# A change to a kernel

A Trainium2 kernel in raw Bass. Each change is traced through the code before it is run; then its result is given, and at the end why.

## The inputs

From the reference program:

~~~python
D_MODEL = 1024
BATCH = 1
SEQ = 256
DEPTH = 1
CHUNK = 64
D_MIX = D_MODEL
D_CONV = D_MIX // 2
CONV_K = 3
D_SSM = D_MIX - D_CONV
SSM_HEADDIM = 64
SSM_HEADS = D_SSM // SSM_HEADDIM
SSM_GROUPS = 2
SSM_STATE = 128
SSM_CONV_K = 4
D_XBC = D_SSM + 2 * SSM_GROUPS * SSM_STATE
D_IN_PROJ = 3 * D_CONV + D_SSM + D_XBC + SSM_HEADS
N_EXPERTS = 64
TOP_K = 8
N_EXPERT_GROUPS = 8
TOPK_GROUPS = 4
D_EXPERT = 256
D_SHARED = 256
ROUTED_SCALE = 2.5
EPS = 1e-6
kernel_name = "hybrid_conv_ssd_moe_adaln_block"
_drawn_inputs = setup_inputs
def setup_inputs(seed: int = 0) -> dict:
    key = jax.random.key(seed)
    ks = iter(jax.random.split(key, 32))
    L = DEPTH
    def nrm(shape, scale):
        return jax.random.normal(next(ks), shape, jnp.float32) * scale
    x = nrm((BATCH, SEQ, D_MODEL), 1.0)
    c = nrm((BATCH, D_MODEL), 1.0)
    w_ada = nrm((L, D_MODEL, 6 * D_MODEL), 0.5 * D_MODEL ** -0.5)
    b_ada = nrm((L, 6 * D_MODEL), 0.02)
    norm_mix_g = 1.0 + nrm((L, D_MODEL), 0.02)
    w_in = nrm((L, D_MODEL, D_IN_PROJ), D_MODEL ** -0.5)
    conv_a_w = nrm((L, CONV_K, D_CONV), CONV_K ** -0.5)
    ssm_conv_w = nrm((L, SSM_CONV_K, D_XBC), SSM_CONV_K ** -0.5)
    ssm_conv_b = nrm((L, D_XBC), 0.02)
    dt0 = jnp.exp(jax.random.uniform(next(ks), (L, SSM_HEADS), jnp.float32, math.log(1e-3), math.log(1e-1)))
    ssm_dt_bias = dt0 + jnp.log(-jnp.expm1(-dt0))
    ssm_a_log = jnp.log(jax.random.uniform(next(ks), (L, SSM_HEADS), jnp.float32, 1.0, 16.0))
    ssm_d = 1.0 + nrm((L, SSM_HEADS), 0.1)
    ssm_norm_g = 1.0 + nrm((L, D_SSM), 0.02)
    w_out = nrm((L, D_MIX, D_MODEL), D_MIX ** -0.5)
    norm_ffn_g = 1.0 + nrm((L, D_MODEL), 0.02)
    w_router = nrm((L, D_MODEL, N_EXPERTS), D_MODEL ** -0.5)
    router_bias = nrm((L, N_EXPERTS), 0.01)
    we_gate = nrm((L, N_EXPERTS, D_MODEL, D_EXPERT), D_MODEL ** -0.5)
    we_up = nrm((L, N_EXPERTS, D_MODEL, D_EXPERT), D_MODEL ** -0.5)
    we_down = nrm((L, N_EXPERTS, D_EXPERT, D_MODEL), D_EXPERT ** -0.5)
    ws_gate = nrm((L, D_MODEL, D_SHARED), D_MODEL ** -0.5)
    ws_up = nrm((L, D_MODEL, D_SHARED), D_MODEL ** -0.5)
    ws_down = nrm((L, D_SHARED, D_MODEL), D_SHARED ** -0.5)
    norm_final_g = 1.0 + nrm((D_MODEL,), 0.02)
    return {"x": x, "c": c, "w_ada": w_ada, "b_ada": b_ada, "norm_mix_g": norm_mix_g,
            "w_in": w_in, "conv_a_w": conv_a_w, "ssm_conv_w": ssm_conv_w, "ssm_conv_b": ssm_conv_b,
            "ssm_dt_bias": ssm_dt_bias, "ssm_a_log": ssm_a_log, "ssm_d": ssm_d, "ssm_norm_g": ssm_norm_g,
            "w_out": w_out, "norm_ffn_g": norm_ffn_g, "w_router": w_router, "router_bias": router_bias,
            "we_gate": we_gate, "we_up": we_up, "we_down": we_down,
            "ws_gate": ws_gate, "ws_up": ws_up, "ws_down": ws_down, "norm_final_g": norm_final_g}
def setup_inputs(seed=0):
    import zlib
    import numpy as np
    out = dict(_drawn_inputs(seed))
    spreads = {}
    factors = {}
    for name, (base, spread) in spreads.items():
        noise = np.random.default_rng([zlib.crc32(name.encode()), seed]).standard_normal(out[name].shape)
        drawn = base * np.exp(spread * noise) if base else spread * noise
        out[name] = __import__('jax').numpy.asarray(drawn.astype(out[name].dtype))
    for name, factor in factors.items():
        out[name] = (out[name] * factor).astype(out[name].dtype)
    return out
~~~

## The kernel

This version passes the check below. Parts that the changes do not touch are left out, as marked.

~~~python
from contextlib import ExitStack
import concourse.bass as bass
from concourse import mybir
P = 128
F32 = mybir.dt.float32
BF16 = mybir.dt.bfloat16
F32R = mybir.dt.float32r
U32 = mybir.dt.uint32
ALU = mybir.AluOpType
ACT = mybir.ActivationFunctionType
AX = mybir.AxisListType
D = 1024
KD = D // P
TT = 2
TOK = TT * P
DC = 512
DS = 512
NH = 8
# ... lines 19 to 31 left out
FT = FE // P
ROUTED_SCALE = 2.5
NSLOT = 5
PIECE = 768
LASTP = 776
SLOTW = KD * LASTP
GU = 2 * KD * FE
FIXED = 1
# ... lines 40 to 45 left out
UNIT_OF = [i for i, unit in enumerate(UNITS) for _ in unit]
FIRST_POS = [UNIT_OF.index(i) for i in range(len(UNITS))]
N_EXP = {WIDE: 1, NARROW: 1, PAIR: 2}
ROWS = {WIDE: 128, NARROW: 64, PAIR: 32}
EXPERTS = []
for p, kind in enumerate(KIND):
    if p < 2 * FIXED and kind == WIDE:
        EXPERTS.append([p // 2])
    else:
        first = max([FIXED - 1] + [q for qs in EXPERTS for q in qs]) + 1
# ... lines 56 to 62 stand in the diff
NWIDE = KIND.count(WIDE) - FIXED
NNARROW = KIND.count(NARROW)
KIND_OF = [KIND[p] for p in POS_OF]
# ... lines 66 to 79 stand in the diff
OUT_ORDER = [4, 5, 6, 7, 2, 3, 0, 1]
ORDER = [21, 22, 23, 18, 19, 20, 16, 17, 12, 13, 14, 15, 8, 9, 10, 11, 6, 7, 4, 5, 2, 3, 0, 1]
CONVS = [5, 6, 7, 2, 3, 4, 0, 1]
# ... lines 83 to 94 stand in the diff
    with ExitStack() as ctx:
        def sb(name, shape, dt=F32):
            return ctx.enter_context(nc.sbuf_tensor(name, shape, dt))
        def sem(name):
            return ctx.enter_context(nc.semaphore(name))
        ring = sb("ring", [P, NSLOT - 1, SLOTW])
        X = sb("X", [P, TT, D])
        hT_at = nc.sbuf_base
        hT = sb("hT", [P, KD, TOK])
        MOD = sb("MOD", [P, 6 * D])
# ... lines 105 to 109 left out
        ident = sb("ident", [P, P])
# ... lines 111 to 119 left out
        COL = sb("COL", [P, R_END])
        ccol = sb("ccol", [P, KD])
# ... lines 122 to 127 left out
        AB1 = sb("AB1", [P, 2 * KD])
# ... lines 129 to 148 left out
        PS = ctx.enter_context(nc.psum_tensor("PS", [P, 8, 512], F32))
# ... lines 150 to 161 left out
        prm = DTX[0:R_END, 0, 0:P]
        Ef = part(3 * NH * P)
        E = Ef.rearrange("p (h v n) -> p v h n", v=3, h=NH)
        YC = part(KD * TOK).rearrange("p (b n) -> p b n", b=KD)
        CBT = part(3 * NG * P).rearrange("p (v g n) -> p v g n", v=3, g=NG)
        XN = YC.rearrange("p b n -> p (b n)").rearrange("p (t n) -> p t n", t=TT)
        T1 = Ef[:, 0:2 * D].rearrange("p (t n) -> p t n", t=TT)
# ... lines 169 to 176 stand in the diff
        o[0] = 2 * TT * D
        SG = part(2 * FE).rearrange("p (b n) -> p b n", b=2)
        HID = part(2 * FE).rearrange("p (b n) -> p b n", b=2)
        HTT = part(2 * FE).rearrange("p (b n) -> p b n", b=2)
        y_at = arena_at + 4 * o[0]
        o[0] += 2 * D
# ... lines 183 to 212 left out
        capb = XTf[:, 2 * D:2 * D + P]
        loaded = [sem(f"loaded{s}") for s in range(NSLOT)]
        gu_loaded = [sem(f"gu_loaded{s}") for s in range(NSLOT)]
        down_loaded = [sem(f"down_loaded{s}") for s in range(NSLOT)]
        x_in = sem("x_in")
# ... lines 218 to 224 stand in the diff
        small_in = sem("small_in")
        params_in = sem("params_in")
        gains_in = sem("gains_in")
        mod_zero = sem("mod_zero")
        consts = sem("consts")
# ... lines 230 to 235 left out
        xnT_ready = sem("xnT_ready")
        prm_ps = sem("prm_ps")
        col_ready = sem("col_ready")
        ada_acc = sem("ada_acc")
        modcol_ps = sem("modcol_ps")
        modrow_ps = sem("modrow_ps")
        modrow_ready = sem("modrow_ready")
        h1_ready = sem("h1_ready")
        h1_odd = sem("h1_odd")
        ab1_ready = sem("ab1_ready")
        dtrow_ps = sem("dtrow_ps")
        dtrow_ready = sem("dtrow_ready")
# ... lines 248 to 257 left out
        proj_mm = sem("proj_mm")
        proj_evac = sem("proj_evac")
# ... lines 260 to 344 left out
        def bank(b):
            return PS[:, b, :]
# ... lines 347 to 352 stand in the diff
            return ring4[:] if s == NSLOT - 1 else ring[:, s, :]
        def gu_w(s):
            return slot_mem(s)[:, 0:GU].rearrange("p (a k n) -> p a k n", a=2, k=KD)
        def down_w(s):
            return slot_mem(s)[:, GU:GU + FT * D].rearrange("p (c n) -> p c n", c=FT)
        def gu_cols(w, k, c=None):
            cols = w[:, :, k, :].rearrange("p a (n c) -> p a c n", c=FT)
            return cols if c is None else cols[:, :, c, :]
        def parts_before(p):
            return sum(2 if kind == WIDE else 1 for kind in KIND[:p])
        def unit_cols(i):
            first, where = 0, {}
# ... lines 365 to 368 left out
            return where, first
        def cols_of(p):
            where, _ = unit_cols(UNIT_OF[p])
            return where[EXPERTS[p][0]][0], where[EXPERTS[p][-1]][1]
        def gather_steps(p):
            i, place = UNIT_OF[p], p - FIRST_POS[UNIT_OF[p]]
            steps = max(1, len(UNITS[i]) - 1)
            if i + 1 == len(UNITS) or place >= steps:
                return [], []
# ... lines 378 to 383 stand in the diff
            return sum(q >= FIXED for p in range(NPOS) if UNIT_OF[p] <= i for q in EXPERTS[p])
        def of_unit(i):
# ... lines 386 to 388 left out
        def y_part(y, p, h):
            c0 = 512 * (halves(p) - 1 - h)
            return y[:, c0:c0 + 512]
        @block.sync
        def _(sp):
            def load_gate_up(s, wg, wu, done):
                sp.dma_start(slot_mem(s)[:, 0:GU // 2], wg.rearrange("(p k) n -> p (k n)", p=P)).then_inc(done, 16)
                sp.dma_start(slot_mem(s)[:, GU // 2:GU], wu.rearrange("(p k) n -> p (k n)", p=P)).then_inc(done, 16)
# ... lines 397 to 426 stand in the diff
                    sp.dma_start(ring[:, s, 0:(k1 - k0) * D].rearrange("p (k n) -> p k n", n=D),
                                 w_out[0, k0 * P:k1 * P, :].rearrange("(k p) n -> p k n", p=P)
                                 ).then_inc(loaded[s], 16)
                else:
                    user[s] = (sy_ps, TT)
                    load_gate_up(s, ws_gate[0], ws_up[0], loaded[s])
                    load_down(s, ws_down[0], loaded[s])
            def expert(q):
                return sp.value_load(order[0:1, q - FIXED:q - FIXED + 1], min_val=0, max_val=NE - 1)
            for q in range(FIXED):
                s = SLOT[q]
                sp.wait_ge(*user[s])
                load_gate_up(s, we_gate[0, q], we_up[0, q], gu_loaded[s])
                load_down(s, we_down[0, q], down_loaded[s])
            sp.wait_ge(order_ready, 2)
            before = None
            for q in range(FIXED, NE):
                s = SLOT[q]
                e = expert(q)
                if q >= NSLOT:
                    sp.wait_ge(gu_done, POS_OF[PROC[q - NSLOT]] + 1)
                elif s == NSLOT - 1:
                    sp.wait_ge(h2_ready, TT)
                    sp.wait_ge(sgu_ps, TT)
                else:
                    sp.wait_ge(*user[s])
                load_gate_up(s, we_gate[0, e], we_up[0, e], gu_loaded[s])
                if before is not None:
                    if q - 1 >= NSLOT:
                        sp.wait_ge(down_ps, parts_before(POS_OF[PROC[q - 1 - NSLOT]] + 1))
                    load_down(SLOT[q - 1], we_down[0, before], down_loaded[SLOT[q - 1]])
                before = e
            sp.wait_ge(down_ps, parts_before(POS_OF[PROC[NE - 1 - NSLOT]] + 1))
            load_down(SLOT[NE - 1], we_down[0, before], down_loaded[SLOT[NE - 1]])
            over = sp.value_load(oflag[0:1, 0:1], min_val=0, max_val=1)
            with sp.If(over > 0):
                for r in range(2):
                    with sp.Fori(0, NE) as e:
                        sp.wait_ge(more_done, e + (NE * r + 1))
                        load_gate_up(0, we_gate[0, e], we_up[0, e], more_loaded)
                        load_down(0, we_down[0, e], more_loaded)
            with sp.Else():
                sp.nop()
            for t in range(TT):
                sp.wait_ge(out_ready, t + 1)
                sp.dma_start(out[0, t * P:(t + 1) * P, :], X[:, t, :]).then_inc(stored, 16)
            sp.wait_ge(stored, 16 * TT)
        @block.gpsimd
        def _(pool):
            count = [0]
            def link(ins):
# ... lines 478 to 487 stand in the diff
            link(pool.memset(onesb[:], 1.0))
            link(pool.affine_select(out=trib[:], in_=onesb[:], compare_op=ALU.is_ge, fill=0.0, base=-1,
# ... lines 490 to 495 left out
            link(pool.iota(tokid[:], pattern=[[P, TT]], base=-TOK, channel_multiplier=1,
# ... lines 497 to 502 left out
            pool.memset(CC, 0.0).then_inc(consts, 1)
# ... lines 504 to 545 left out
        def _(act):
            count = [0]
            def link(ins):
                count[0] += 1
                ins.then_inc(act_step, 1)
                act.wait_ge(act_step, count[0])
# ... lines 552 to 554 left out
            act.dma_start(prm[R_NG:R_NM, :], ssm_norm_g[0].rearrange("(b q) -> b q", q=P)).then_inc(params_in, 16)
            act.dma_start(prm[R_NM:R_END, :], norm_mix_g[0].rearrange("(b q) -> b q", q=P)).then_inc(params_in, 16)
            act.dma_start(hrow[:, 0, :], ssm_dt_bias[0].partition_broadcast(P)).then_inc(small_in, 16)
            act.dma_start(hrow[:, 1, :], ssm_a_log[0].partition_broadcast(P)).then_inc(small_in, 16)
            for half in range(2):
                act.dma_start(dskip[HD * half:HD * half + HD, :],
                              ssm_d[0].rearrange("(b q) -> q b", q=2)[half].partition_broadcast(HD),
                              allow_slow_non_contiguous=True).then_inc(small_in, 16)
# ... lines 563 to 572 stand in the diff
            act.wait_ge(ms_ready, 1)
            act.activation(small[:, 4:6], small[:, 2:4], ACT.Sqrt).then_inc(std_ready, 1)
            act.wait_ge(rstd_ready, 1)
            act.wait_ge(ss_ready, TT)
            for t in range(TT):
                act.activation(XN[:, t, :], X[:, t, :], ACT.Copy, scale=small[:, 6 + t:7 + t]).then_inc(xn_ready, 1)
            act.wait_ge(prm_ps, 1)
            act.copy(COL[:], PS[:, 7, 0:R_END]).then_inc(col_ready, 1)
# ... lines 581 to 591 stand in the diff
            def exp_step(n, dst, src):
                act.wait_ge(exp_in, n)
                act.activation(dst, src, ACT.Exp).then_inc(exp_out, 1)
# ... lines 595 to 598 left out
            def silu_conv(b):
                nconv[0] += 1
                act.wait_ge(conv_ready, nconv[0])
                act.activation(XC[:, b, :], XC[:, b, :], ACT.Silu,
                               bias=COL[:, R_CB + b:R_CB + b + 1]).then_inc(xbc_ready, 1)
            act.wait_ge(consts, 1)
            for q, m in enumerate(ORDER):
# ... lines 606 to 612 stand in the diff
                    act.activation(SZ[:, m - 12, :], src, ACT.Silu).then_inc(proj_evac, 1)
                elif m >= 8:
                    act.copy(CU[:, m - 8, :], src).then_inc(proj_evac, 1)
                elif m >= 4:
                    act.copy(CC[:, m - 4, CK - 1:CK - 1 + TOK], src).then_inc(proj_evac, 1)
                else:
                    act.copy(CB[:, m, :], src).then_inc(proj_evac, 1)
                if q == 11:
                    for b in CONVS:
# ... lines 622 to 629 left out
            def copy_mod_rows(rows):
                for r in rows:
                    act.wait_ge(modrow_ps, r + 1)
                    act.copy(MOD[:, 2 * D + 512 * r:2 * D + 512 * r + 512],
                             bank(r % 2 if r < 6 else 2 + r % 2)).then_inc(modrow_ready, 1)
# ... lines 635 to 661 left out
            def copy_xT(i, pairs):
                for j in pairs:
                    if j % 2 == 0:
                        _, w = unit_cols(i)
                        act.wait_ge(xT_ps, 4 * i + j + 1)
                        act.copy(XT[:, i % 2, 2 * j:2 * j + 2, 0:w],
                                 bank(xt_bank(4 * i + j)).rearrange("p (k n) -> p k n", k=2)[:, :, 0:w]).then_inc(xT_act, 1)
# ... lines 669 to 678 left out
            def y_high(p, h):
                act.wait_ge(down_ps, parts_before(p) + h + 1)
                act.copy(y_part(YHI, p, h), bank(5)).then_inc(yhi_ready, 1)
# ... lines 682 to 695 left out
            with act.If(over > 0):
                for r in range(2):
                    with act.Fori(0, NE) as e:
                        for half in range(2):
                            act.wait_ge(more_xT_ps, e * 2 + (2 * NE * r + half + 1))
                            act.copy(XTf[:, 512 * half:512 * half + 512], bank(4)).then_inc(more_xT, 1)
# ... lines 702 to 705 left out
                        for half in range(2):
                            act.wait_ge(more_down_ps, e * 2 + (2 * NE * r + half + 1))
                            act.copy(YHI[:, 512 * half:512 * half + 512], bank(5)).then_inc(more_yhi, 1)
            with act.Else():
                act.nop()
            for t in range(TT):
                act.wait_ge(fin_ss, t + 1)
                act.activation(SH[:, t, :], X[:, t, :], ACT.Square, accum_out=small[:, t:t + 1]).then_inc(ss_ready, 1)
# ... lines 714 to 716 left out
        def _(dve):
            counts = {}
            def signal(ins, s):
                ins.then_inc(s, 1)
                counts[id(s)] = counts.get(id(s), 0) + 1
                return counts[id(s)]
            def link(ins, s=None):
                s = dve_step if s is None else s
                dve.wait_ge(s, signal(ins, s))
            def ada(j):
                n = load_no(A, j)
# ... lines 728 to 734 stand in the diff
                    link(ins, ada_acc if k == k1 - 1 else None)
            dve.wait_ge(ss_ready, TT)
            link(dve.tensor_scalar(small[:, 2:4], small[:, 0:2], 1.0 / D, EPS, ALU.mult, ALU.add), ms_ready)
# ... lines 738 to 761 stand in the diff
                                   PS[:, 7, 0:TT * NH].rearrange("p (t h) -> p t h", t=TT),
                                   hrow[:, 0, :].unsqueeze(1).to_broadcast([P, TT, NH]), ALU.add))
# ... lines 764 to 780 left out
            dve.wait_ge(consts, 1)
            link(dve.tensor_tensor(AB.rearrange("p t h n -> p (t h) n"), a_.unsqueeze(2).to_broadcast([P, TT * NH, P]),
                                   tri[:].unsqueeze(1).to_broadcast([P, TT * NH, P]), ALU.mult), a_ready)
            evac = {m: q + 1 for q, m in enumerate(ORDER)}
            def conv(b):
                dve.wait_ge(proj_evac, evac[16 + b])
                w = [COL[:, R_CS + k * XB + b:R_CS + k * XB + b + 1] for k in range(SK)]
                link(dve.tensor_scalar(XC[:, b, :], XP[:, b, 0:TOK], w[0], None, ALU.mult))
                for k in range(1, SK):
                    link(dve.scalar_tensor_tensor(out=XC[:, b, :], in0=XP[:, b, k:k + TOK], scalar=w[k],
                                                  in1=XC[:, b, :], op0=ALU.mult, op1=ALU.add),
# ... lines 792 to 810 stand in the diff
                                         bank(t).rearrange("p (h n) -> p h n", h=NH),
                                         dt_[:, t * NH:(t + 1) * NH].unsqueeze(2).to_broadcast([P, NH, HD]),
                                         ALU.mult), dtx_ready)
            for t in range(TT):
                dve.wait_ge(csrow_ps, t + 1)
                for v in ([0] if t == 0 else [2, 1]):
                    for h in range(NH):
                        src = PS[:, h // 4, (h % 4) * P:(h % 4) * P + P]
                        if v != 1:
                            ins = dve.tensor_scalar(E[:, v, h, :], src, csv[:, t * NH + h:t * NH + h + 1], 0.0,
                                                    ALU.subtract, ALU.min)
                        else:
                            ins = dve.tensor_scalar(E[:, v, h, :], src, csv[:, 3 * NH + h:3 * NH + h + 1], 0.0,
# ... lines 824 to 830 left out
            for g in range(NG):
                for v in range(3):
                    src = PS[:, g, v * P:(v + 1) * P]
                    if v != 1:
                        ins = dve.tensor_tensor(CBT[:, v, g, :], src, tri[:], ALU.mult)
                    else:
                        ins = dve.tensor_copy(CBT[:, v, g, :], src)
                    signal(ins, cb_used)
            dve.wait_ge(cb_used, 3 * NG)
            dve.wait_ge(decay_ready, 3)
            for v in range(3):
                for g in range(NG):
# ... lines 843 to 849 stand in the diff
                signal(dve.scalar_tensor_tensor(out=YC[:, CBLK + b, :], in0=XC[:, b, :], scalar=dskip[:, b:b + 1],
                                                in1=src, op0=ALU.mult, op1=ALU.add), y_used)
            dve.wait_ge(y_used, CBLK)
            yb = YC[:, CBLK:2 * CBLK, :]
            link(dve.tensor_tensor(yb, yb, SZ, ALU.mult))
# ... lines 855 to 860 stand in the diff
                signal(dve.scalar_tensor_tensor(out=YC[:, CBLK + b, :], in0=YC[:, CBLK + b, :],
                                                scalar=COL[:, R_NG + b:R_NG + b + 1], in1=RSB[:, 1, :],
                                                op0=ALU.mult, op1=ALU.mult), yb_ready)
            for b in (2, 3, 0, 1):
                dve.wait_ge(proj_evac, max(evac[4 + b], evac[8 + b], evac[b]))
                cc = CC[:, b, CK - 1:CK - 1 + TOK]
                link(dve.tensor_tensor(cc, cc, CU[:, b, :], ALU.mult))
                w = [COL[:, R_CA + k * CBLK + b:R_CA + k * CBLK + b + 1] for k in range(CK)]
                link(dve.tensor_scalar(YC[:, b, :], CC[:, b, 0:TOK], w[0], None, ALU.mult))
                for k in range(1, CK):
# ... lines 871 to 877 stand in the diff
                    r = 2 * t + h
                    cols = slice(512 * h, 512 * h + 512)
                    dve.wait_ge(mix_ps, r + 1)
                    link(dve.tensor_tensor(T1[:, t, cols], bank(2 + r), MOD[:, 2 * D + 512 * h:2 * D + 512 * h + 512],
                                           ALU.mult))
                    link(dve.tensor_tensor(X[:, t, cols], X[:, t, cols], T1[:, t, cols], ALU.add), x2_ready)
# ... lines 884 to 940 left out
            def gather_matrix(i):
                where, _ = unit_cols(i)
                dve.wait_ge(cur_copied, staged(i))
                for u, q in enumerate(of_unit(i)):
                    c0, c1 = where[q]
# ... lines 946 to 958 left out
            def decode(i):
                dve.wait_ge(slot_ps, i + 1)
                n = len(UNITS[i])
                cols = slice(FIRST_POS[i], FIRST_POS[i] + n)
                ps = PS[:, 7, SLOT_COL:SLOT_COL + n * NCOL].rearrange("p (e c) -> p e c", e=n)
                dve.tensor_scalar(tokf[:, cols], ps[:, :, 0], float(TOK), None, ALU.add).then_inc(slot_ready, 1)
                dve.tensor_reduce(gate[:, cols], ps[:, :, 1:4], AX.X, ALU.add).then_inc(slot_ready, 1)
# ... lines 966 to 986 left out
            def copy_xT(i, pairs):
                for j in pairs:
                    if j % 2 == 1:
                        _, w = unit_cols(i)
# ... lines 991 to 1047 left out
            with dve.If(over > 0):
                dve.wait_ge(summed, NPOS)
                dve.tensor_copy(capb[0:NE, :], keycol[0:NE, 4:5].to_broadcast([NE, P])).then_inc(more_cap, 1)
# ... lines 1051 to 1055 left out
                for r in range(2):
# ... lines 1057 to 1059 left out
                    with dve.Fori(0, NE) as e:
# ... lines 1061 to 1067 left out
                        dve.tensor_scalar(tokf[:, 0:1], PS[:, 7, 0:1], float(TOK), None, ALU.add).then_inc(more_slot, 1)
                        dve.tensor_reduce(gate[:, 0:1], PS[:, 7, 1:4], AX.X, ALU.add).then_inc(more_slot, 1)
# ... lines 1070 to 1076 left out
                        for half in range(2):
                            cols = slice(512 * half, 512 * half + 512)
                            dve.wait_ge(more_yhi, e * 2 + (2 * NE * r + half + 1))
# ... lines 1080 to 1086 left out
            for t in range(TT):
                link(dve.tensor_tensor(SH[:, t, :].rearrange("p (a n) -> p a n", a=2), PS[:, 2 * t:2 * t + 2, :],
                                       MOD[:, 5 * D:6 * D].rearrange("p (a n) -> p a n", a=2), ALU.mult))
                link(dve.tensor_tensor(X[:, t, :], X[:, t, :], SH[:, t, :], ALU.add), fin_ss)
            for t in range(TT):
                dve.wait_ge(ss_ready, 2 * TT + t + 1)
                link(dve.tensor_scalar(small[:, 2 + t:3 + t], small[:, t:t + 1], 1.0 / D, EPS, ALU.mult, ALU.add),
                     fin_ms)
                dve.wait_ge(fin_std, t + 1)
                link(dve.reciprocal(small[:, 8 + t:9 + t], small[:, 4 + t:5 + t]))
                link(dve.scalar_tensor_tensor(out=X[:, t, :], in0=X[:, t, :], scalar=small[:, 8 + t:9 + t],
# ... lines 1098 to 1139 stand in the diff
                    m = pe.matmul(PS[:, 7, t * NH:(t + 1) * NH], dtrow[:, t * P:(t + 1) * P], lastcols[:],
                                  start=True, stop=True)
                m.then_inc(dt_ps, 1)
# ... lines 1143 to 1156 stand in the diff
                pe.wait_ge(a_ready, 1)
                for t in range(TT):
                    pe.matmul(PS[:, 7, 32 + t * NH:32 + (t + 1) * NH], tri[:], dtv[:, 9, t * NH:(t + 1) * NH],
# ... lines 1160 to 1182 left out
            def y_heads():
                pe.wait_ge(wts_ready, 3 * NG)
                for h in range(NH):
                    b, r = h // 2, (h % 2) * HD
                    c0 = (b % 2) * TOK
                    lhs = [DTX[:, t, h * HD:(h + 1) * HD] for t in range(TT)]
                    pe.matmul(PS[r:r + HD, b // 2, c0:c0 + TOK], lhs[0], E[:, 0:2, h, :], start=True, stop=False)
                    m = pe.matmul(PS[r:r + HD, b // 2, c0 + P:c0 + TOK], lhs[1], E[:, 2, h, :], start=False, stop=True)
                m.then_inc(y_ps, 1)
            def y_squares():
                pe.wait_ge(sq_ready, 1)
                for b in range(CBLK):
# ... lines 1195 to 1204 stand in the diff
                if q == 15:
                    cs_rows(0)
# ... lines 1207 to 1211 left out
                    y_heads()
                if q == 21:
# ... lines 1214 to 1220 stand in the diff
                pe.matmul(dst, ones[:], MOD[:, c0:c0 + 512], start=True, stop=True).then_inc(modrow_ps, 1)
            pe.wait_ge(y_used, CBLK)
# ... lines 1223 to 1238 left out
            pe.wait_ge(proj_evac, NQ)
            for j in range(2):
                n = load_no(O, j)
                pe.wait_ge(loaded[slot_of(n)], loaded_count(n))
            for t in range(TT):
                for h in range(2):
                    for place, k in enumerate(OUT_ORDER):
                        j = 0 if k < OUT_K[0][1] else 1
                        n = load_no(O, j)
                        if t == 0 and h == 0 and k < CBLK:
                            pe.wait_ge(ya_ready, place - CBLK + 1)
                        w = ring[:, slot_of(n), 0:6 * D].rearrange("p (k n) -> p k n", n=D)
                        m = pe.matmul(bank(2 + 2 * t + h), YC[:, k, t * P:(t + 1) * P],
# ... lines 1252 to 1258 stand in the diff
                        h2_transposes(0)
            ns = load_no(S, 0)
            def shared_gate_up(t, ks):
                for k in ks:
                    m = pe.matmul(bank(6 - 2 * t).rearrange("p (a c n) -> p a c n", a=2, c=FT), hT[:, k, t * P:(t + 1) * P],
                                  gu_cols(gu_w(slot_of(ns)), k), start=(k == 0), stop=(k == KD - 1))
# ... lines 1265 to 1281 left out
            def slot_values(i):
                pe.wait_ge(onehot_ready, 2 * sum(len(of_unit(j)) for j in range(i + 1)))
# ... lines 1284 to 1296 left out
            def gather(i, pairs):
                for j in pairs:
                    _, w = unit_cols(i)
                    n = 4 * i + j
                    if j == 0:
                        pe.wait_ge(gmat_ready, 2 * sum(len(of_unit(u)) for u in range(i + 1)))
# ... lines 1303 to 1315 left out
            def gate_up(p):
                i = UNIT_OF[p]
                c0, c1 = cols_of(p)
# ... lines 1319 to 1321 left out
                for q in EXPERTS[p]:
                    pe.wait_ge(gu_loaded[SLOT[q]], 32 * USE[q])
# ... lines 1324 to 1345 left out
            def down(p, half):
                if half == 0:
                    pe.wait_ge(hidT_ready, p + 1)
                    for q in EXPERTS[p]:
                        pe.wait_ge(down_loaded[SLOT[q]], 16 * USE[q])
                pe.wait_ge(ylo_ready, parts_before(p) + half)
# ... lines 1352 to 1385 left out
            pe.wait_ge(loaded[slot_of(ns)], loaded_count(ns))
# ... lines 1387 to 1447 left out
            with pe.If(over > 0):
                pe.wait_ge(more_cap, 1)
                pe.matmul(PS[:, 7, 0:NE], capb[0:NE, :], ident[0:NE, 0:NE], start=True, stop=True).then_inc(more_cap_ps, 1)
# ... lines 1451 to 1519 left out
~~~

## The check

Each version is built for the chip and then run in the instruction-level simulator with its race detector on. The run must end, and the outputs must be finite and agree with the reference within bounds. A version can fail by a data race, a semaphore race, a deadlock, NaN or inf, wrong values, a read of memory that it has not written, or a refusal by the build. The simulator fills memory that was never written with NaN and refuses most reads of bytes that still belong to an earlier tile. The race detector takes semaphore waits and drains, with what follows from them, as order. Queue order serves between TensorE's matmuls and transposes, except in the row-tile case below; on another engine it does not order a compute instruction's write after an earlier compute instruction's read, whatever the distance. It also counts as data races, when nothing orders them, two engines on one PSUM bank and 32-partition quadrant, reads included; two matmuls from different row tiles of one tiling mode into one bank and quadrant; and two Pool instructions in which different Q7 cores both read or both write the same 16 partitions, the cores being counted from each operand's start partition. A wait on an engine's compute instruction covers its earlier compute instructions. Most reads of SBUF or PSUM bytes last written under another tensor's name are refused, padding included.

## Change 1, to the kernel above

~~~diff
--- before.py
+++ after.py
@@ -56,7 +56,7 @@
         EXPERTS.append(list(range(first, first + N_EXP[kind])))
 PROC = [q for qs in EXPERTS for q in qs]
 POS_OF = [p for q in range(NE) for p in range(NPOS) if q in EXPERTS[p]]
-SLOT, USE = [2, 0, 3, 4, 1], [1] * NSLOT
+SLOT, USE = [2, 1, 3, 4, 0], [1] * NSLOT
 for q in range(NSLOT, NE):
     SLOT.append(SLOT[PROC[q - NSLOT]])
     USE.append(USE[PROC[q - NSLOT]] + 1)
@@ -66,14 +66,17 @@
 RANK = [{WIDE: 0, NARROW: NWIDE, PAIR: NWIDE + NNARROW}[KIND_OF[q]] + KIND_OF[FIXED:q].count(KIND_OF[q])
         for q in range(FIXED, NE)]
 NCOL = 4
+MODCOL = 200
 SLOT_COL = 256
 PICK_COL = 320
 BIG = 100000.0
 R_CA, R_CS, R_CB, R_NG, R_NM = 0, CK * CBLK, CK * CBLK + SK * XB, CK * CBLK + SK * XB + XB, 56
 R_END = R_NM + KD
-A, I, O, S = "ada", "in", "out", "shared"
-LOADS = [(A, 0, 0), (A, 1, 1), (A, 2, 2), (I, 3, 3), (I, 2, 0), (A, 3, 1), (A, 4, 2), (I, 1, 1), (A, 5, 2),
-         (I, 0, 3), (A, 6, 2), (O, 0, 0), (A, 7, 2), (S, 0, 1), (A, 8, 2), (O, 1, 3)]
+A, I, O, S, H = "ada", "in", "out", "shared", "first"
+LOADS = [(H, 0, 0), (H, 1, 1), (I, 3, 3), (H, 2, 2), (H, 3, 1), (I, 2, 0), (A, 0, 1), (A, 1, 2), (I, 1, 3),
+         (I, 0, 1), (A, 3, 0), (A, 2, 2), (O, 0, 3), (A, 4, 0), (A, 5, 2), (O, 1, 1), (S, 0, 0)]
+FIRST_K = [(0, 6), (6, 8)]
+ADA_ORDER = [0, 1, 3, 2, 4, 5]
 ADA_COLS = 2 * D
 ADA_K = [(0, 3), (3, 6), (6, 8)]
 OUT_K = [(0, 6), (6, 8)]
@@ -83,12 +86,13 @@
 LATE = 384
 NQ = len(ORDER)
 QB = 5
-def n_dmas(what):
-    return 3 if what == S else 1
+def n_dmas(n):
+    what, j, _ = LOADS[n]
+    return 3 if what == S else 0 if what == H or (what, j) == (I, 3) else 1
 def slot_of(n):
     return LOADS[n][2]
 def loaded_count(n):
-    return 16 * sum(n_dmas(what) for what, _, s in LOADS[:n + 1] if s == slot_of(n))
+    return 16 * sum(n_dmas(m) for m in range(n + 1) if slot_of(m) == slot_of(n))
 def build(nc, x, c, w_ada, b_ada, norm_mix_g, w_in, conv_a_w, ssm_conv_w, ssm_conv_b, ssm_dt_bias,
           ssm_a_log, ssm_d, ssm_norm_g, w_out, norm_ffn_g, w_router, router_bias, we_gate, we_up,
           we_down, ws_gate, ws_up, ws_down, norm_final_g, out):
@@ -169,8 +173,8 @@
         SQ = Ef[:, 0:CBLK * TOK].rearrange("p (b n) -> p b n", b=CBLK)
         RSB = Ef[:, CBLK * TOK:CBLK * TOK + 2 * TOK].rearrange("p (b n) -> p b n", b=2)
         AB = MOD[:, 0:TT * NH * P].rearrange("p (t h n) -> p t h n", t=TT, h=NH)
-        mod1 = Ef[:, 0:512]
-        bias1 = Ef[:, 512:1024]
+        mod1 = Ef[:, 0:512].rearrange("p (h n) -> p h n", h=2)
+        bias1 = Ef[:, 512:1024].rearrange("p (h n) -> p h n", h=2)
         dtrow = Ef[:, 1024:1024 + TOK]
         o[0] = 0
         h2_at = arena_at
@@ -218,7 +222,9 @@
         ada_used = sem("ada_used")
         mod1_ready = sem("mod1_ready")
         bias1_in = sem("bias1_in")
-        in3_late = sem("in3_late")
+        first_in = [sem(f"first{j}_in") for j in range(4)]
+        in3_in = [sem(f"in3_half{j}_in") for j in range(2)]
+        ident_ready = sem("ident_ready")
         small_issued = sem("small_issued")
         bada_in = sem("bada_in")
         ccol_in = sem("ccol_in")
@@ -347,6 +353,11 @@
         def ada_w(n):
             k0, k1 = ADA_K[LOADS[n][1] % 3]
             return ring[:, slot_of(n), 0:(k1 - k0) * ADA_COLS].rearrange("p (k n) -> p k n", n=ADA_COLS)
+        def first_w(j):
+            k0, k1 = FIRST_K[j % 2]
+            c0 = (k1 - k0) * D * (j // 2) if j % 2 else 0
+            s = slot_of(load_no(H, j))
+            return ring[:, s, c0:c0 + (k1 - k0) * D].rearrange("p (k s n) -> p k s n", k=k1 - k0, s=2)
         def load_no(what, j):
             return [load[:2] for load in LOADS].index((what, j))
         def slot_mem(s):
@@ -378,6 +389,8 @@
             n = KD // 2 // steps
             pairs = list(range(place * n, place * n + n))
             return pairs[:n // 2], pairs[n // 2:]
+        def proj_bank(q):
+            return 1 if q == QB else 2 + q % QB
         def xt_bank(n):
             return 4 + n % 2 if n < 4 else 4
         def staged(i):
@@ -397,30 +410,43 @@
             def load_down(s, wd, done):
                 sp.dma_start(down_w(s), wd.rearrange("(p c) n -> p c n", p=P)).then_inc(done, 16)
             sp.dma_start(ccol[:], c[0].rearrange("(p k) -> p k", p=P)).then_inc(ccol_in, 16)
+            sp.dma_start(X[:], x[0].rearrange("(t p) d -> p t d", p=P)).then_inc(x_in, 16)
+            def load_in3(half):
+                k0, k1 = 4 * half, 4 * half + 4
+                sp.dma_start(ring[:, slot_of(load_no(I, 3)), 0:KD * LASTP].rearrange("p (k n) -> p k n", k=KD)[:, k0:k1, :],
+                             w_in[0, :, PIECE * 3:PIECE * 3 + LASTP].rearrange("(k p) n -> p k n", p=P)[:, k0:k1, :]
+                             ).then_inc(in3_in[half], 16)
             user = {}
             nin = 0
             for n, (what, j, s) in enumerate(LOADS):
-                if s in user:
+                if s in user and what != H:
                     sp.wait_ge(*user[s])
-                if what == A:
-                    user[s] = (ada_used, j + 1) if j < 3 else (ada_acc, j - 2)
-                    c0, (k0, k1) = ADA_COLS * (j // 3), ADA_K[j % 3]
+                if what == H:
+                    user[s] = (ada_used, 4 if j % 2 else j + 1)
+                    half, (k0, k1) = j // 2, FIRST_K[j % 2]
+                    for sc in range(2):
+                        c0 = D * sc + 512 * half
+                        sp.dma_start(first_w(j)[:, :, sc, :],
+                                     w_ada[0, :, c0:c0 + 512].rearrange("(p k) n -> p k n", p=P)[:, k0:k1, :]
+                                     ).then_inc(first_in[j], 16)
+                    if j == 1:
+                        sp.wait_ge(small_issued, 1)
+                    if j == 3:
+                        load_in3(1)
+                elif what == A:
+                    user[s] = (ada_acc, ADA_ORDER.index(j) + 1)
+                    c0, (k0, k1) = 2 * D + ADA_COLS * (j // 3), ADA_K[j % 3]
                     sp.dma_start(ada_w(n), w_ada[0, :, c0:c0 + ADA_COLS].rearrange("(p k) n -> p k n", p=P)[:, k0:k1, :]
                                  ).then_inc(loaded[s], 16)
-                    if j == 0:
-                        sp.dma_start(X[:], x[0].rearrange("(t p) d -> p t d", p=P)).then_inc(x_in, 16)
-                        sp.wait_ge(small_issued, 1)
                 elif what == I:
                     nin += 1
                     user[s] = (proj_mm, 6 * nin)
-                    w = LASTP if j == 3 else PIECE
-                    dst = ring[:, s, 0:KD * w].rearrange("p (k n) -> p k n", k=KD)
-                    src = w_in[0, :, PIECE * j:PIECE * j + w].rearrange("(k p) n -> p k n", p=P)
                     if j == 3:
-                        sp.dma_start(dst[:, :, LATE:w], src[:, :, LATE:w]).then_inc(in3_late, 16)
-                        sp.dma_start(dst[:, :, 0:LATE], src[:, :, 0:LATE]).then_inc(loaded[s], 16)
+                        load_in3(0)
                     else:
-                        sp.dma_start(dst, src).then_inc(loaded[s], 16)
+                        sp.dma_start(ring[:, s, 0:KD * PIECE].rearrange("p (k n) -> p k n", k=KD),
+                                     w_in[0, :, PIECE * j:PIECE * j + PIECE].rearrange("(k p) n -> p k n", p=P)
+                                     ).then_inc(loaded[s], 16)
                 elif what == O:
                     user[s] = (mix_ps, 2 * TT)
                     k0, k1 = OUT_K[j]
@@ -478,10 +504,11 @@
                 count[0] += 1
                 ins.then_inc(pool_step, 1)
                 pool.wait_ge(pool_step, count[0])
-            pool.memset(MOD[:, 2 * D:6 * D], 0.0).then_inc(mod_zero, 1)
             link(pool.memset(ident[:], 0.0))
             link(pool.affine_select(out=ident[:], in_=ident[:], compare_op=ALU.not_equal, fill=1.0, base=0,
                                     pattern=[[-1, P]], channel_multiplier=1))
+            pool.memset(MOD[:, 2 * D:6 * D], 0.0).then_inc(mod_zero, 1)
+            pool.nop().then_inc(ident_ready, 1)
             link(pool.memset(ones[:], 1.0))
             link(pool.affine_select(out=tri[:], in_=ones[:], compare_op=ALU.is_ge, fill=0.0, base=0,
                                     pattern=[[1, P]], channel_multiplier=-1))
@@ -563,10 +590,10 @@
             act.dma_start(rbias[:], router_bias[0].partition_broadcast(P)).then_inc(small_in, 16)
             act.nop().then_inc(small_issued, 1)
             for g in range(4):
-                act.dma_start(bias1[32 * g:32 * g + 32, :],
-                              b_ada[0, 512 * g:512 * g + 512].partition_broadcast(32)).then_inc(bias1_in, 16)
-            act.wait_ge(mod_zero, 1)
-            act.dma_start(MOD[0:1, 2 * D:6 * D], b_ada[0:1, 2 * D:6 * D]).then_inc(bada_in, 16)
+                for half in range(2):
+                    c0 = D * (g // 2) + 512 * half + 256 * (g % 2)
+                    act.dma_start(bias1[32 * g:32 * g + 32, half, :],
+                                  b_ada[0, c0:c0 + 256].partition_broadcast(32)).then_inc(bias1_in, 16)
             act.wait_ge(x_in, 16)
             for t in range(TT):
                 act.activation(XN[:, t, :], X[:, t, :], ACT.Square, accum_out=small[:, t:t + 1]).then_inc(ss_ready, 1)
@@ -581,11 +608,15 @@
             act.wait_ge(xnT_ps, 1)
             for b in range(4):
                 act.copy(hT[:, 2 * b:2 * b + 2, :].rearrange("p k n -> p (k n)"), bank(2 + b)).then_inc(xnT_ready, 1)
-            act.wait_ge(ab1_ready, 1)
             act.wait_ge(xnT_ready, 4)
-            for k in range(1, KD, 2):
-                act.activation(hT[:, k, :], hT[:, k, :], ACT.Identity, bias=AB1[:, KD + k:KD + k + 1],
-                               scale=AB1[:, k:k + 1]).then_inc(h1_odd, 1)
+            for half in range(2):
+                if half == 1:
+                    act.wait_ge(mod_zero, 1)
+                    act.dma_start(MOD[0:1, 2 * D:6 * D], b_ada[0:1, 2 * D:6 * D]).then_inc(bada_in, 16)
+                act.wait_ge(ab1_ready, half + 1)
+                for k in (4 * half + 1, 4 * half + 3):
+                    act.activation(hT[:, k, :], hT[:, k, :], ACT.Identity, bias=AB1[:, KD + k:KD + k + 1],
+                                   scale=AB1[:, k:k + 1]).then_inc(h1_odd, 1)
             act.dma_start(WR[:], w_router[0].rearrange("(p k) n -> p k n", p=P)).then_inc(gains_in, 16)
             act.dma_start(gffn[:], norm_ffn_g[0].partition_broadcast(P)).then_inc(gains_in, 16)
             act.dma_start(gfin[:], norm_final_g.partition_broadcast(P)).then_inc(gains_in, 16)
@@ -606,7 +637,7 @@
                 if m < 4 or (8 <= m < 12):
                     act.wait_ge(conv_ready, XB)
                 act.wait_ge(proj_mm, q + 1)
-                src = PS[:, 2 + q % QB, 0:TOK]
+                src = PS[:, proj_bank(q), 0:TOK]
                 if m >= 16:
                     act.copy(XP[:, m - 16, SK - 1:SK - 1 + TOK], src).then_inc(proj_evac, 1)
                 elif m >= 12:
@@ -728,7 +759,8 @@
                 w = ada_w(n)
                 k0, k1 = ADA_K[j % 3]
                 dve.wait_ge(loaded[slot_of(n)], loaded_count(n))
-                dst = MOD[:, ADA_COLS * (j // 3):ADA_COLS * (j // 3) + ADA_COLS]
+                c0 = 2 * D + ADA_COLS * (j // 3)
+                dst = MOD[:, c0:c0 + ADA_COLS]
                 for k in range(k0, k1):
                     ins = dve.scalar_tensor_tensor(out=dst, in0=w[:, k - k0, :], scalar=ccol[:, k:k + 1], in1=dst,
                                                    op0=ALU.mult, op1=ALU.add)
@@ -738,24 +770,27 @@
             dve.wait_ge(std_ready, 1)
             link(dve.reciprocal(small[:, 6:8], small[:, 4:6]), rstd_ready)
             dve.wait_ge(small_in, 16 * 5)
-            dve.wait_ge(bias1_in, 16 * 4)
-            dve.wait_ge(ada_used, 3)
-            dve.tensor_tensor(mod1, bank(1), bias1, ALU.add).then_inc(mod1_ready, 1)
-            dve.wait_ge(modcol_ps, 1)
-            dve.wait_ge(col_ready, 1)
-            link(dve.scalar_tensor_tensor(out=AB1[:, 0:KD], in0=PS[:, 0, KD:2 * KD], scalar=1.0,
-                                          in1=COL[:, R_NM:R_END], op0=ALU.add, op1=ALU.mult))
-            link(dve.tensor_copy(AB1[:, KD:2 * KD], PS[:, 0, 0:KD]), ab1_ready)
-            dve.wait_ge(xnT_ready, 4)
-            for k in range(0, KD, 2):
-                ins = dve.tensor_scalar(hT[:, k, :], hT[:, k, :], AB1[:, k:k + 1], AB1[:, KD + k:KD + k + 1],
-                                        ALU.mult, ALU.add)
-                signal(ins, h1_ready)
+            dve.wait_ge(bias1_in, 16 * 8)
+            for half in range(2):
+                dve.wait_ge(ada_used, 2 * half + 2)
+                dve.tensor_tensor(mod1[:, half, :], PS[:, 1 - half, 0:256], bias1[:, half, :], ALU.add).then_inc(mod1_ready, 1)
+                dve.wait_ge(modcol_ps, half + 1)
+                if half == 0:
+                    dve.wait_ge(col_ready, 1)
+                    dve.wait_ge(xnT_ready, 4)
+                k0, c0 = 4 * half, MODCOL + 8 * half
+                link(dve.scalar_tensor_tensor(out=AB1[:, k0:k0 + 4], in0=PS[:, 7, c0 + 4:c0 + 8], scalar=1.0,
+                                              in1=COL[:, R_NM + k0:R_NM + k0 + 4], op0=ALU.add, op1=ALU.mult))
+                link(dve.tensor_copy(AB1[:, KD + k0:KD + k0 + 4], PS[:, 7, c0:c0 + 4]), ab1_ready)
+                for k in (k0, k0 + 2):
+                    ins = dve.tensor_scalar(hT[:, k, :], hT[:, k, :], AB1[:, k:k + 1], AB1[:, KD + k:KD + k + 1],
+                                            ALU.mult, ALU.add)
+                    signal(ins, h1_ready)
             dve.wait_ge(consts, 1)
             link(dve.tensor_reduce(lastcols[:], ident[:].rearrange("p (g n) -> p n g", g=4)[:, 32 - NH:32, :], AX.X,
                                    ALU.add))
             dve.wait_ge(dtrow_ps, 1)
-            dve.tensor_copy(dtrow, PS[:, 1, 0:TOK]).then_inc(dtrow_ready, 1)
+            dve.tensor_copy(dtrow, PS[:, 7, TOK:2 * TOK]).then_inc(dtrow_ready, 1)
             s_, n_, u_, w_, z_, z2_, p_, dt_, a_ = (dtv[:, i, :] for i in (0, 1, 2, 3, 4, 5, 6, 7, 9))
             dve.wait_ge(dt_ps, 1)
             link(dve.tensor_tensor(s_.rearrange("p (t h) -> p t h", t=TT),
@@ -792,19 +827,15 @@
                          conv_ready if k == SK - 1 else None)
             dve.wait_ge(ccol_in, 16)
             dve.wait_ge(bada_in, 16)
-            ada(3)
-            ada(4)
             for b in CONVS[0:3]:
                 conv(b)
-            ada(5)
-            for b in CONVS[3:6]:
+            ada(0)
+            for b in CONVS[3:8]:
                 conv(b)
             dve.wait_ge(cs_ps, 1)
             link(dve.tensor_copy(csv[:, 0:3 * NH], PS[:, 7, 32:32 + 3 * NH]))
             link(dve.tensor_tensor(csv[:, 3 * NH:4 * NH], csv[:, 2 * NH:3 * NH], csv[:, 0:NH], ALU.subtract), cs_ready)
-            for b in CONVS[6:8]:
-                conv(b)
-            ada(6)
+            ada(1)
             dve.wait_ge(xsT_ps, 1)
             for t in range(TT):
                 signal(dve.tensor_tensor(DTX[:, t, :].rearrange("p (h n) -> p h n", h=NH),
@@ -843,7 +874,7 @@
                     e = E[:, v, HPG * g:HPG * g + HPG, :]
                     signal(dve.tensor_tensor(e, e, CBT[:, v, g, :].unsqueeze(1).to_broadcast([P, HPG, P]),
                                              ALU.mult), wts_ready)
-            ada(7)
+            ada(3)
             dve.wait_ge(y_ps, 1)
             for b in range(CBLK):
                 src = PS[:, b // 2, (b % 2) * TOK:(b % 2) * TOK + TOK]
@@ -855,6 +886,7 @@
             link(dve.tensor_tensor(SQ, yb, yb, ALU.mult), sq_ready)
             dve.wait_ge(yss_ps, 1)
             link(dve.tensor_scalar(RSB[:, 0, :], PS[:, 7, 0:TOK], 1.0 / DS, EPS, ALU.mult, ALU.add), yms_ready)
+            ada(2)
             dve.wait_ge(ystd_ready, 1)
             link(dve.reciprocal(RSB[:, 1, :], RSB[:, 0, :]))
             for b in range(CBLK):
@@ -871,7 +903,8 @@
                     link(dve.scalar_tensor_tensor(out=YC[:, b, :], in0=CC[:, b, k:k + TOK], scalar=w[k],
                                                   in1=YC[:, b, :], op0=ALU.mult, op1=ALU.add))
                 signal(dve.tensor_tensor(YC[:, b, :], YC[:, b, :], CB[:, b, :], ALU.mult), ya_ready)
-            ada(8)
+            ada(4)
+            ada(5)
             dve.wait_ge(modrow_ready, 2)
             for t in range(TT):
                 for h in range(2):
@@ -1098,42 +1131,63 @@
                                               in1=gfin[:], op0=ALU.mult, op1=ALU.mult), out_ready)
         @block.tensor
         def _(pe):
-            pe.wait_ge(consts, 1)
+            pe.wait_ge(ident_ready, 1)
             pe.wait_ge(params_in, 16 * 5)
             pe.transpose(PS[:, 7, 0:R_END], prm, ident[0:R_END, 0:R_END]).then_inc(prm_ps, 1)
-            def ada_rows(part_no):
-                n = load_no(A, part_no)
-                k0, k1 = ADA_K[part_no]
-                pe.wait_ge(loaded[slot_of(n)], loaded_count(n))
-                for k in range(k0, k1):
-                    for g in range(4):
-                        m = pe.matmul(PS[32 * g:32 * g + 32, 1, :], ccol[:, k:k + 1].to_broadcast([P, 32]),
-                                      ada_w(n)[:, k - k0, 512 * g:512 * g + 512], start=(k == 0), stop=(k == KD - 1))
-                m.then_inc(ada_used, 1)
-            pe.wait_ge(ccol_in, 16)
-            ada_rows(0)
-            ada_rows(1)
             pe.wait_ge(xn_ready, TT)
             for k in range(KD):
                 for t in range(TT):
                     m = pe.transpose(PS[:, 2 + k // 2, (k % 2) * TOK + t * P:(k % 2) * TOK + t * P + P],
                                      XN[:, t, k * P:(k + 1) * P], ident[:])
             m.then_inc(xnT_ps, 1)
-            ada_rows(2)
-            pe.wait_ge(mod1_ready, 1)
-            for q in range(4):
-                m = pe.matmul(PS[:, 0, q:2 * KD:4], mod1[:, q * P:(q + 1) * P], ident[:, 0:P:32], start=True, stop=True)
-            m.then_inc(modcol_ps, 1)
-            n3 = load_no(I, 3)
-            pe.wait_ge(in3_late, 16)
+            def ada_rows(half, part_no):
+                j = 2 * half + part_no
+                k0, k1 = FIRST_K[part_no]
+                pe.wait_ge(first_in[j], 32)
+                for k in range(k0, k1):
+                    for g in range(4):
+                        m = pe.matmul(PS[32 * g:32 * g + 32, 1 - half, 0:256], ccol[:, k:k + 1].to_broadcast([P, 32]),
+                                      first_w(j)[:, k - k0, g // 2, 256 * (g % 2):256 * (g % 2) + 256],
+                                      start=(k == 0), stop=(k == KD - 1))
+                m.then_inc(ada_used, 1)
+            def mod_cols(half):
+                pe.wait_ge(mod1_ready, half + 1)
+                c0 = MODCOL + 8 * half
+                for b in range(2):
+                    m = pe.matmul(PS[:, 7, c0 + b:c0 + 8:2], mod1[:, half, b * P:(b + 1) * P], ident[:, 0:P:32],
+                                  start=True, stop=True)
+                m.then_inc(modcol_ps, 1)
+            w3 = ring[:, slot_of(load_no(I, 3)), 0:KD * LASTP].rearrange("p (k n) -> p k n", k=KD)
+            def dt_rows(half):
+                pe.wait_ge(in3_in[half], 16)
+                for k in range(4 * half, 4 * half + 4):
+                    pe.wait_ge(h1_odd if k % 2 else h1_ready, k // 2 + 1)
+                    g = k % 4
+                    m = pe.matmul(PS[32 * g:32 * g + 32, 7, TOK:2 * TOK], w3[:, k, LASTP - 32:LASTP], hT[:, k, :],
+                                  start=(half == 0), stop=(half == 1))
+                if half == 1:
+                    m.then_inc(dtrow_ps, 1)
+            def project_half(q, half):
+                for k in range(4 * half, 4 * half + 4):
+                    mm = pe.matmul(PS[:, proj_bank(q), 0:TOK], w3[:, k, (ORDER[q] % 6) * P:(ORDER[q] % 6) * P + P],
+                                   hT[:, k, :], start=(k == 0), stop=(k == KD - 1))
+                if half == 1:
+                    mm.then_inc(proj_mm, 1)
+            pe.wait_ge(ccol_in, 16)
+            ada_rows(0, 0)
+            ada_rows(0, 1)
+            mod_cols(0)
             pe.wait_ge(col_ready, 1)
-            w3 = ring[:, slot_of(n3), 0:KD * LASTP].rearrange("p (k n) -> p k n", k=KD)
-            for k in range(KD):
-                pe.wait_ge(h1_odd if k % 2 else h1_ready, k // 2 + 1)
-                g = k % 4
-                m = pe.matmul(PS[32 * g:32 * g + 32, 1, 0:TOK], w3[:, k, LASTP - 32:LASTP], hT[:, k, :],
-                              start=(k < 4), stop=(k >= 4))
-            m.then_inc(dtrow_ps, 1)
+            dt_rows(0)
+            for q in range(3):
+                project_half(q, 0)
+            ada_rows(1, 0)
+            project_half(3, 0)
+            ada_rows(1, 1)
+            project_half(4, 0)
+            mod_cols(1)
+            project_half(5, 0)
+            dt_rows(1)
             def dt_cols():
                 pe.wait_ge(dtrow_ready, 1)
                 for t in range(TT):
@@ -1143,14 +1197,12 @@
             def project(q):
                 m = ORDER[q]
                 n = load_no(I, m // 6)
-                if q % 6 == 0 and q or q == 3:
+                if q % 6 == 0:
                     pe.wait_ge(loaded[slot_of(n)], loaded_count(n))
-                width = LASTP if m // 6 == 3 else PIECE
-                w = ring[:, slot_of(n), 0:KD * width].rearrange("p (k n) -> p k n", k=KD)
-                if q >= QB:
-                    pe.wait_ge(proj_evac, q - QB + 1)
+                w = ring[:, slot_of(n), 0:KD * PIECE].rearrange("p (k n) -> p k n", k=KD)
+                pe.wait_ge(proj_evac, q - QB + 1)
                 for k in range(KD):
-                    mm = pe.matmul(PS[:, 2 + q % QB, 0:TOK], w[:, k, (m % 6) * P:(m % 6) * P + P], hT[:, k, :],
+                    mm = pe.matmul(PS[:, proj_bank(q), 0:TOK], w[:, k, (m % 6) * P:(m % 6) * P + P], hT[:, k, :],
                                    start=(k == 0), stop=(k == KD - 1))
                 mm.then_inc(proj_mm, 1)
             def cs_cols():
@@ -1195,10 +1247,13 @@
                     m = pe.matmul(PS[:, 7, 0:TOK], ones[:], SQ[:, b, :], start=(b == 0), stop=(b == CBLK - 1))
                 m.then_inc(yss_ps, 1)
             for q in range(NQ):
-                project(q)
+                if q < 6:
+                    project_half(q, 1)
+                else:
+                    project(q)
                 if q == 0:
                     dt_cols()
-                if q == 5:
+                if q == 6:
                     cs_cols()
                 if q == 13:
                     xs_transposes()
@@ -1214,7 +1269,7 @@
                     y_squares()
             def mod_rows(r):
                 c0 = 2 * D + 512 * r
-                pe.wait_ge(ada_acc, 3 * (r // 4 + 1))
+                pe.wait_ge(ada_acc, 4 if r < 4 else 6)
                 if r >= 2:
                     pe.wait_ge(modrow_ready, r - 1)
                 dst = bank(r % 2 if r < 6 else 2 + r % 2)
@@ -1252,7 +1307,7 @@
                                       w[:, k - OUT_K[j][0], 512 * h:512 * h + 512],
                                       start=(place == 0), stop=(place == KD - 1))
                     m.then_inc(mix_ps, 1)
-                    if (t, h) == (0, 0):
+                    if (t, h) == (0, 1):
                         for r in range(4, 6):
                             mod_rows(r)
                     if (t, h) == (1, 0):
~~~

### Trace

1. Hunks in order.
   - `SLOT` starts `[2, 1, 3, 4, 0]`.
   - `LOADS` gains four `H` loads. `MODCOL = 200`, `FIRST_K` and `ADA_ORDER` are new.
   - `n_dmas`/`loaded_count` count 0 for `H` and for `(I, 3)`.
   - `mod1` and `bias1` become two halves of 256.
   - New semaphores `first_in`, `in3_in`, `ident_ready`; new helpers `first_w`, `proj_bank`.
   - The SP load loop is rewritten.
   - Pool moves the `MOD` memset after `ident`.
   - ACT splits the `bias1` DMAs, moves the `MOD` bias DMA and does the odd `hT` blocks in halves.
   - DVE forms `mod1`, `AB1` and the even `hT` blocks in halves, reads bank 7 for the mod columns and `dtrow`, and reorders `ada`.
   - PE rewrites its prologue; `project_half` serves q < 6; `mod_rows` has new thresholds.

2. Ring reuse. `H0` takes slot 0 at 6*1024 = 6144 of 6208 words. `H1` takes slot 1 at 0:2048, and `H3` takes slot 1 at 2048:4096, because `c0 = (k1 - k0) * D * (j // 2)`. `H3` skips the user wait but lands on bytes disjoint from `H1`. `ada_used` counts (0,0), (0,1), (1,0), (1,1) as 1 to 4. `I2` into slot 0 waits for 1, `A0` into slot 1 for 4, `A1` into slot 2 for 3, and `I1` into slot 3 for `proj_mm` 6. Each value covers the last reader.

3. Later loads. `I0` waits `ada_acc` 1, `A3` `proj_mm` 12, `A2` `ada_acc` 2, `O0` `proj_mm` 18, `A4` `ada_acc` 3, `A5` `ada_acc` 4, `O1` `proj_mm` 24, and `S` `ada_acc` 5. With order 0, 1, 3, 2, 4, 5 these match the DVE sequence. At the end slot 2 holds `A5` (waits 6), slots 1 and 3 hold `O` (`mix_ps` 4), and slot 0 holds `S` (`sy_ps`), which fits the new `SLOT`. Loaded totals for slot 0 are 16, 32, 48, 96, agreeing with I2, A3, A4 and S.

4. Can SP block for ever? Before its first user wait (`I2`, `ada_used` 1) it has issued `H0` to `H3` and both halves of `I3`. The only wait among them is `small_issued`, which ACT gives early. `A0` needs `ada_used` 4, whose inputs are all issued by then. `ada(0)` follows three convs that need only q = 0..2. No cycle appears.

5. Pool. `pool.nop().then_inc(ident_ready, 1)` is a sequencer instruction, so it does not itself prove completion of earlier work. The `link` on the `affine_select` waits on `pool_step` before it, so `ident` has landed when the nop runs. The memset of `MOD` has its own `mod_zero`, which ACT waits on before its DMA.

6. Projection banks. `proj_bank` gives 2, 3, 4, 5, 6, 1 for q = 0..5, then 3, 4, 5, 6, 2 for 6..10. `project(6)` waits `proj_evac` 2, which covers q = 1 in bank 3. `project(10)` waits 6. Do the first halves overwrite the transposes in banks 2 to 5? `dt_rows(0)` waits on `h1_ready`, and DVE passes `dve.wait_ge(xnT_ready, 4)` before it, so all four copies are done. Bank 1 is free for q = 5, since `mod_cols(0)` waited on `mod1_ready` 1. `ada_rows` gives each `g` its own quadrant, so those groups keep separate bits.

7. Mod column layout. For half 0, `PS[:, 7, c0 + b:c0 + 8:2]` is 200, 202, 204, 206 for b = 0 and 201..207 for b = 1. Row group g carries part g // 2, block pair g % 2, so 200..203 are shift and 204..207 scale. That agrees with the `AB1` reads at `c0` and `c0 + 4`.

8. Bank 7 now takes traffic that used to go to banks 0 and 1. Who else is in it at that moment? ACT runs `act.copy(COL[:], PS[:, 7, 0:R_END]).then_inc(col_ready, 1)`, columns 0:64 across all partitions. `mod_cols(0)` writes columns 200..207 across all partitions, so bank and quadrants coincide. The PE waits ahead of it are `ident_ready`, `params_in`, `xn_ready` 2, `ccol_in`, `first_in[0]`, `first_in[1]` and `mod1_ready` 1. `pe.wait_ge(col_ready, 1)` stands one line after `mod_cols(0)`.

9. Is the order implied through another engine? `xn_ready` comes from ACT instructions issued before the `COL` copy, so it does not cover it. `mod1_ready` 1 is raised by the DVE add, whose preceding waits on signals from other engines and DMAs are `ss_ready`, `std_ready`, `small_in`, `bias1_in` and `ada_used` 2. All the ACT increments there precede the copy. DVE's own `dve.wait_ge(col_ready, 1)` comes after `modcol_ps` 1, hence after the matmul. The first `H` loads wait for nothing ACT does after the copy. No printed chain reaches the copy, and these prologues are printed up to this point, so the ACT read and the PE write are unordered. The Trainium skill's PSUM page says a ScalarE read and a TensorE write in one bank and quadrant collide even at disjoint columns.

10. Accumulation in bank 7. `dt_rows(0)` writes columns 256:512 with `start=(half == 0)`; `dt_rows(1)` adds with `start=False`. Between them `mod_cols(1)` runs with `start=True` on all 128 partitions of bank 7. By the PSUM page, `first_mm` clears the written bits of the whole bank in each quadrant it writes. The accumulating matmuls for k = 4..7 then find clear bits and overwrite, so `dtrow` loses k = 0..3. On a chip the decay and dt values would be finite but wrong. This is a second, certain fault.

11. Other bank 7 neighbours. `dt_rows(0)` follows `h1_ready` 1, which is after DVE's half 0 reads. `dt_rows(1)` waits `h1_ready` 3, after the half 1 reads. `mod_cols(1)` follows those same half 0 waits. `dt_cols` waits `dtrow_ready`, so those pairs are ordered.

12. Tail changes. `mod_rows` waits `ada_acc` 4 for r < 4, and parts 0, 1, 3, 2 make part 2 the fourth, so columns 2D to 4D are complete. For later rows it waits 6. `ada(4)` and `ada(5)` come before DVE's `modrow_ready` wait, so neither side blocks. Lines 1223 to 1238 are left out and not needed here.

13. Weighing. The unordered pair in bank 7, the ACT `COL` copy against `mod_cols(0)`, lacks an ordering wait whatever the timing, and it is met early in the run. The cleared partial sum of step 10 comes only later. The forecast is a data race reported first, with wrong values the next likeliest outcome.

Verdict before the run: it fails with a data race (chance of passing: 3 in 100).

### Result

The version failed with a data race.

~~~text
PsumBankConflict: PSUM bank conflict (core 0): PE WRITE(PS) and the earlier Activation READ(PS) both use PSUM bank 7, partitions 0-31, and nothing orders them: the earlier instruction is Activation instruction #24 and engine PE is only synchronized with Activation instructions through #23.
Prior Instruction I-3356 : ACT TensorCopy wait:S[prm_ps]>=1 out=[dt.float32@COL_set:[[64, 128], [1, 64]]] in=[dt.float32@PS_set+3584:[[4096, 128], [1, 64]]]  update:S[col_ready]++1
Current Instruction I-5363 :  PE Matmult wait:S[mod1_ready]>=1 out=[dt.float32@PS_set+3784:[[4096, 128], [2, 4]]] in=[dt.float32@ident_set:[[128, 128], [32, 4]], dt.float32@arena_set+7208:[[13352, 128], [1, 128]]] start_tensor_calc=True stop_tensor_calc=True tile_size=(128, 128) tile_position=(0, 0) 
~~~

## Trying a fix

Steps 8 and 9 found this fault: I-5363 is `mod_cols(0)`, writing 3784 - 3584 = column 200 of bank 7; I-3356 is ACT's `COL` copy, instruction #24, with PE synchronized only through #23. The columns need bank 0, which also cures the cleared sum of step 10.

~~~diff
--- before.py
+++ after.py
@@ -780,7 +780,7 @@
                     dve.wait_ge(xnT_ready, 4)
                 k0, c0 = 4 * half, MODCOL + 8 * half
-                link(dve.scalar_tensor_tensor(out=AB1[:, k0:k0 + 4], in0=PS[:, 7, c0 + 4:c0 + 8], scalar=1.0,
+                link(dve.scalar_tensor_tensor(out=AB1[:, k0:k0 + 4], in0=PS[:, 0, c0 + 4:c0 + 8], scalar=1.0,
                                               in1=COL[:, R_NM + k0:R_NM + k0 + 4], op0=ALU.add, op1=ALU.mult))
-                link(dve.tensor_copy(AB1[:, KD + k0:KD + k0 + 4], PS[:, 7, c0:c0 + 4]), ab1_ready)
+                link(dve.tensor_copy(AB1[:, KD + k0:KD + k0 + 4], PS[:, 0, c0:c0 + 4]), ab1_ready)
                 for k in (k0, k0 + 2):
                     ins = dve.tensor_scalar(hT[:, k, :], hT[:, k, :], AB1[:, k:k + 1], AB1[:, KD + k:KD + k + 1],
@@ -1155,5 +1155,5 @@
                 c0 = MODCOL + 8 * half
                 for b in range(2):
-                    m = pe.matmul(PS[:, 7, c0 + b:c0 + 8:2], mod1[:, half, b * P:(b + 1) * P], ident[:, 0:P:32],
+                    m = pe.matmul(PS[:, 0, c0 + b:c0 + 8:2], mod1[:, half, b * P:(b + 1) * P], ident[:, 0:P:32],
                                   start=True, stop=True)
                 m.then_inc(modcol_ps, 1)
~~~

Bank 7 then sees `dt_rows(0)` only after `col_ready`, and no start falls between its two halves. In bank 0, `ada_rows(1, 0)` overwrites columns 200 to 207 only after `h1_ready` has shown DVE's reads done, and `mod_cols(1)` follows `mod1_ready` 2. Later users of bank 0 come after `h1_ready` 3 in `dt_rows(1)`. No count changes. The remaining risk is a second fault hidden in the large change or its left-out neighbours. Chance of passing: 84 in 100.

The patched version passed the check.

The run confirms that the patched version passes; it was not run on a chip. The patch cures both faults by separation of banks, adds no wait and keeps the change's two halves. "The columns need bank 0" is too strong: an earlier `col_ready` wait would also end the race, though not the cleared sum. The sum's cure follows from the code, since no run tested that part alone.

## Why change 1 failed

The columns are disjoint, but the rule goes by bank and quadrant; the check and the PSUM page both state it. Before the change the mod columns went to `PS[:, 0, q:2 * KD:4]` and the dt rows to bank 1, so a `col_ready` wait after the mod columns was harmless.

On a chip an overlap raises `PSUM_COLLISION` and can corrupt the read. PE does much work between, so overlap looks unlikely, but no wait forbids it (not run).

The trace in hindsight. Steps 8 and 9 decided it, naming the exact ACT copy and PE matmul and the wait that came one line late. One phrase in step 9 is false: "these prologues are printed up to this point". A few ACT lines before `act.dma_start(prm[R_NG:R_NM, :]` are left out; they precede the copy, so the finding stands.

Step 10's second fault is real by the code and the PSUM page. The race stopped the check first, so this second fault was never reached in a run. The patched version lacks it: `mod_cols(1)` writes bank 0, and the open `dt_rows` sums stay in bank 7.

To carry over. When small matmul results are moved into a PSUM bank that already serves others, list every access to that bank by bank and quadrant. Check that waits, direct or through another engine, order each other engine's accesses against the new writes in the same bank and quadrant. Check also that no `start=True` of another group falls in a bank and quadrant where an accumulation group is still open.
